# A change to a kernel

A Trainium2 kernel in raw Bass. Each change is traced through the code before it is run; then its result is given, and at the end why.

## The inputs

From the reference program:

~~~python
D_MODEL = 1024
BATCH = 1
SEQ = 256
DEPTH = 1
CHUNK = 64
GMLP_BLOCK = 128
GMLP_GROUPS = 4
GMLP_WIDTH = D_MODEL
GMLP_GROUP_DIM = GMLP_WIDTH // GMLP_GROUPS
SB_HEADS = 16
SB_HEAD_DIM = 64
SB_WIDTH = SB_HEADS * SB_HEAD_DIM
SB_QBLOCK = 128
D_FF = 2816
N_BRANCHES = 2
D_IN = 2 * GMLP_WIDTH + 3 * SB_WIDTH + N_BRANCHES * D_MODEL
EPS = 1e-6
DEPTH_2 = 2
N_MIXERS = 4
HEAD_DIM = 128
GLA_HEADS = 4
GLA_DK = D_MODEL // 2 // GLA_HEADS
GLA_DV = D_MODEL // GLA_HEADS
GLA_GATE_RANK = 16
GLA_GATE_NORMALIZER = 16.0
GLA_COLS = (GLA_HEADS * GLA_DK, GLA_HEADS * GLA_DK, GLA_HEADS * GLA_DV, GLA_HEADS * GLA_DV, GLA_GATE_RANK)
MOBA_HEADS = D_MODEL // HEAD_DIM
MOBA_BLOCK = 256
MOBA_TOPK = 3
MOBA_QCHUNK = 16
MOBA_COLS = (D_MODEL, D_MODEL, D_MODEL)
ROPE_THETA = 500000.0
ROPE_DIM = HEAD_DIM // 4
NEG_INF = -1e30
GDN_HEADS = D_MODEL // HEAD_DIM
GDN_DK = HEAD_DIM
GDN_WIDTH = GDN_HEADS * GDN_DK
GDN_CONV = 4
HGRN_HEADS = 8
HGRN_F_DIM = 128
def setup_inputs(seed=0):
    out = dict(first_inputs(seed))
    for name, value in second_inputs(seed + 1).items():
        if name != "x":
            out[name + "_2"] = value
    return out
def setup_inputs(seed=0):
    import zlib
    import numpy as np
    out = dict(_drawn_inputs(seed))
    spreads = {}
    factors = {'b_gate': 5.086,
     'gmlp_ln_g': 4.105,
     'gmlp_ln_b': 3.698,
     'ff2_norm': 2.933,
     'gla_b_gk_2': 8.0,
     'gla_norm_g_2': 8.0}
    for name, (base, spread) in spreads.items():
        noise = np.random.default_rng([zlib.crc32(name.encode()), seed]).standard_normal(out[name].shape)
        drawn = base * np.exp(spread * noise) if base else spread * noise
        out[name] = __import__('jax').numpy.asarray(drawn.astype(out[name].dtype))
    for name, factor in factors.items():
        out[name] = (out[name] * factor).astype(out[name].dtype)
    return out
~~~

## The kernel

This version passes the check below. Parts that the changes do not touch are left out, as marked.

~~~python
from contextlib import ExitStack
import numpy as np
import concourse.bass as bass
from concourse import mybir
F32 = mybir.dt.float32
FR = mybir.dt.float32r
I32 = mybir.dt.int32
ALU = mybir.AluOpType
ACT = mybir.ActivationFunctionType
AX = mybir.AxisListType.X
P = 128
D = 1024
FF = 2816
NR = 5
NS = 6
# ... lines 16 to 20 left out
FIRST_EPS = 1e-6
LN_EPS = 1e-5
# ... lines 23 to 35 left out
def build(nc, x, ff1_norm, ff1_w_gate, ff1_w_up, ff1_w_down, mix_norm, w_in, b_gate, gmlp_ln_g, gmlp_ln_b,
# ... lines 37 to 40 left out
    with ctx:
        sems = {}
        def S(name):
            if name not in sems:
                sems[name] = ctx.enter_context(nc.semaphore("s_" + name))
            return sems[name]
        def sb(name, shape, dt=F32, where=ctx):
            return where.enter_context(nc.sbuf_tensor(name, shape, dt))
        st = sb("st", [P, 96])
        raw = sb("raw", [P, NR, 1024])
        wh = sb("wh", [P, NS, 1024], FR)
        wl = sb("wl", [P, NS, 1024], FR)
        X = sb("X", [P, 2, D])
        XTH = sb("XTH", [P, 8, 256], FR)
        XTL = sb("XTL", [P, 8, 256], FR)
        gbc = sb("gbc", [P, D])
        bbc = sb("bbc", [P, D])
        SC = sb("SC", [P, 4, 512])
        ident = sb("ident", [P, P])
# ... lines 60 to 67 left out
        ps = ctx.enter_context(nc.psum_tensor("ps", [P, 8, 512], F32))
        SQ = ps[:, 6, :]
        ss = st[:, 0:4]
        rs = st[:, 8:10]
        bn = st[:, 16:40].rearrange("p (t h s) -> p t h s", t=2, h=2)
        mv = st[:, 40:44].rearrange("p (t s) -> p t s", t=2)
        pos_i = st[:, 48:50].bitcast(I32)
# ... lines 75 to 80 stand in the diff
            ffn_tiles["f1"] = (sb("HHf1", [P, 22, 256], FR, phase), sb("HLf1", [P, 22, 256], FR, phase),
                               sb("SGf1", [P, 2, 512], F32, phase), sb("HBf1", [P, 4, 512], F32, phase))
        with ExitStack() as phase:
            Q, K, V, U, VG = [sb(n, [P, 2, D], F32, phase) for n in ("Q", "K", "V", "U", "VG")]
            YAH, YAL, YBH, YBL = [sb(n, [P, 8, 256], FR, phase) for n in ("YAH", "YAL", "YBH", "YBL")]
# ... lines 86 to 89 left out
            SP_ = SC[:, 0:2, :].rearrange("p a n -> p (a n)")[:, 0:768]
# ... lines 91 to 213 left out
        for half in range(2):
# ... lines 215 to 223 left out
        for half in range(2):
# ... lines 225 to 229 left out
        for key in (("la", 0), ("la", 1), "dec"):
# ... lines 231 to 257 left out
        def filled(key):
            return S("filled"), aux_table[key][1]
        def emptied(key):
            sem, count = aux_table[key][3]
            return S(sem), count
        def high(key):
            return S(f"hi{aux_table[key][0]}"), aux_table[key][4]
        def aux4(key):
            return ps[:, aux_bank(key), :].rearrange("p (k n) -> p k n", k=4)
        def rows(t):
            return slice(t * P, (t + 1) * P)
        def cols(half):
            return slice(512 * half, 512 * half + 512)
        def hsl(half):
            return slice(4 * half, 4 * half + 4)
        SCALED = (1, 2, 3)
        def load_chunk(e, j):
            src, n, width, k0 = chunks[j]
            if j >= NR:
                e.wait_ge(S("wl"), j - NR + 1)
# ... lines 278 to 292 stand in the diff
        def pe_last_fill(key, ins):
            pe_seen["fills"] += 1
            assert aux_table[key][1] == pe_seen["fills"], key
            ins.then_inc(S("filled"), 1)
        def pe_wait_free(e, key):
            for sem, count in filter(None, aux_table[key][2]):
                e.wait_ge(S(sem), count)
        def pe_turn(e, key, srcs):
            pe_wait_free(e, key)
            for i, src in enumerate(srcs):
                ins = e.transpose(ps[:, aux_bank(key), i * P:(i + 1) * P], src, ident[:, :])
# ... lines 304 to 311 stand in the diff
        def wait_parts(key_of):
            def wait(e, part, t, kt):
                if kt % 4 == 0:
                    if part == "h":
                        e.wait_ge(*high(key_of(t, kt // 4)))
                    else:
                        e.wait_ge(*emptied(key_of(t, kt // 4)))
# ... lines 319 to 321 left out
        def pe_products(e, name, t, j, lh, ll, wait):
            b, at, end, width, kts = blocks[name]
            s, (_, n, _, k0) = j % NS, chunks[j]
# ... lines 325 to 329 left out
            for c in range(n):
# ... lines 331 to 334 left out
                if t == 0 and c == 0:
                    e.wait_ge(S("wl"), j + 1)
# ... lines 337 to 346 left out
        def pe_gemm(e, name, lh, ll, wait=None, tail=0):
# ... lines 348 to 359 left out
                yield None
        def pe_plain(e, name, lh, ll, wait=None, tail=0, side=()):
            for now in pe_gemm(e, name, lh, ll, wait, tail):
                if now is None:
# ... lines 364 to 369 stand in the diff
        def pe_last(e, name, lh, ll, stage, wait=None, tail=4):
            b, at, end, width, kts = blocks[name]
            for now in pe_gemm(e, name, lh, ll, wait, tail):
                if now == (1, end - at - 1) and stage in FIRST:
                    for t, h in FIRST[stage]:
                        pe_turn_x(e, stage, t, h)
                yield now
        def pe_ffn(e, f, stage, halves):
            HH, HL, SG, HB = ffn_tiles[f]
            def turn_h(cb, n):
                for t in range(2):
                    e.wait_ge(*ev(f"{f}u{512 * cb}", t))
                    pe_turn(e, ("h", f, cb, t), [HB[:, (2 * cb + t) % 4, rows(k)] for k in range(n // P)])
# ... lines 383 to 393 left out
            for now in pe_gemm(e, f"{f}d0", HH, HL, wait_h):
# ... lines 395 to 400 left out
        def pe_mixer(e):
            done = set()
            e.wait_ge(S("const"), CONSTS)
            def run(name, lh=XTH, ll=XTL, wait=None, tail=0, side=()):
# ... lines 405 to 410 left out
            def mix(half):
                for t in range(2):
                    key = ("mix", t, half)
                    pe_wait_free(e, key)
                    e.wait_ge(*emptied("ws"))
# ... lines 416 to 421 left out
            def turn_ya(half):
                for t in range(2):
                    e.wait_ge(*emptied(("mix", t, half)))
# ... lines 425 to 436 left out
            def attention():
# ... lines 438 to 460 left out
                def scores(k):
                    key, m = ("z", k), k % 2
                    pe_wait_free(e, key)
                    e.wait_ge(*emptied(("qk", k)))
# ... lines 465 to 520 left out
            for now in pe_gemm(e, "wb0", YBH, YBL, wait_yb):
# ... lines 522 to 531 left out
            for now in pe_gemm(e, "wo0", YAH, YAL, wait_parts(lambda t, half: ("m", t, half)), 4):
# ... lines 533 to 538 left out
        def pe_gla(e):
# ... lines 540 to 545 left out
            e.wait_ge(S("wl"), at + 1)
# ... lines 547 to 557 left out
            def gates():
# ... lines 559 to 591 left out
                def head_scores(h):
                    key = ("st", h)
                    pe_wait_free(e, key)
                    if h == 0:
                        for t in range(2):
                            e.wait_ge(*emptied(("qdt", t)))
                            e.wait_ge(*emptied(("kit", t)))
# ... lines 599 to 618 left out
                def head_out(h):
# ... lines 620 to 623 left out
                    e.wait_ge(*emptied(("kv", h)))
# ... lines 625 to 651 left out
            for now in pe_gemm(e, "go0", GTH, GTL, wait_parts(lambda t, half: ("o", t, half)), 4):
# ... lines 653 to 656 left out
        def pe_moba(e):
            done, pt, ot = set(), set(), set()
            def heads():
# ... lines 660 to 665 left out
                for i in range(8 + 1):
                    if i < 8:
                        m, key = i % 2, ("mz", i)
                        pe_wait_free(e, key)
                        e.wait_ge(*emptied(("mqk", i)))
# ... lines 671 to 687 left out
            def values():
                for h0 in range(0, 8, 2):
# ... lines 690 to 692 left out
                    if h0 % 4 == 0:
                        for t in range(2):
                            e.wait_ge(*ev(f"mv{h0 // 4}", t))
                    if h0 >= 4:
                        e.wait_ge(S("vl"), h0 // 2 - 1)
                    for h in range(h0, h0 + 2):
                        e.wait_ge(*emptied(("mpt", h)))
# ... lines 700 to 711 left out
            pe_plain(e, "mk0", XTH, XTL)
            done.add("mk0")
            side.append(heads())
            for name in ("mq1", "mk1", "mv0", "mv1"):
                pe_plain(e, name, XTH, XTL, side=side)
# ... lines 717 to 719 left out
            for now in pe_gemm(e, "mo0", OTH, OTL, wait_ot):
                if now is None:
                    advance(side)
                else:
                    while not {2 * now[1], 2 * now[1] + 1} <= ot:
                        advance(side)
            for now in pe_last(e, "mo1", OTH, OTL, 7):
                if now is None:
                    advance(side)
# ... lines 729 to 737 stand in the diff
            pe_gla(e)
            pe_ffn(e, "f3", 5, LAST[5])
            pe_moba(e)
            pe_ffn(e, "f4", 7, LAST[7])
        def act_program(e):
            at_chunk = {"next": 0, "step": 0, "own": 0, "rows": 0, "squares": None}
            def own(ins):
                at_chunk["own"] += 1
                ins.then_inc(S("act"), 1)
                return at_chunk["own"]
            def high_to(last):
                while at_chunk["next"] <= min(last, len(chunks) - 1):
                    j = at_chunk["next"]
                    m = chunks[j][1] * chunks[j][2]
                    if j >= NS:
                        e.wait_ge(S("used"), j - NS + 1)
                    e.wait_ge(S(f"raw{j % NR}"), 16 * (j // NR + 1))
                    e.activation(wh[:, j % NS, 0:m], raw[:, j % NR, 0:m], ACT.Copy).then_inc(S("wh"), 1)
                    at_chunk["next"] += 1
            def more():
                high_to(at_chunk["step"] + LEAD)
            def block(name, tail=0):
# ... lines 760 to 768 left out
                if tail:
                    high_to(end - tail - 1 + LEAD)
                    yield 0
                    for j in range(end - tail, end - 2):
                        high_to(j + LEAD)
# ... lines 774 to 777 left out
                for t in block(name, tail):
                    if t is None:
                        advance(side)
            def split(key, dst, src):
                e.wait_ge(*filled(key))
# ... lines 783 to 788 stand in the diff
                if at_chunk["squares"] is not None:
                    e.wait_ge(*at_chunk["squares"])
                at_chunk["rows"] += half
                ins = e.activation(SQ, X[:, t, cols(half)], ACT.Square, accum_out=ss[:, 2 * t + half:2 * t + half + 1])
                if half == 0:
                    at_chunk["squares"] = (S("act"), own(ins))
                else:
                    ins.then_inc(S("sq"), 1)
                    at_chunk["squares"] = (S("sq"), at_chunk["rows"])
            def tables(name):
                e.preload_act_table_set(name)
            def first_x(stage):
                for r, h in FIRST.get(stage, ()):
                    split_x(stage, r, h)
            def ffn(f, stage, halves, rs_stage, side):
                HH, HL, SG, HB = ffn_tiles[f]
                left = list(halves)
                def split_h(cb, n):
                    for t in range(2):
                        key = ("h", f, cb, t)
                        m = n // P
                        split(key, HH[:, 4 * cb:4 * cb + m, rows(t)], aux4(key)[:, 0:m, :])
                before = None
                for cb, (c0, n) in enumerate(CBS):
                    name = f"{f}g{c0}"
                    steps = 0
                    for t in block(name, 4 if cb == 0 else 0):
# ... lines 816 to 820 left out
                            continue
                        if cb == 0 and t == 0:
                            while left:
                                split_x(stage, *left.pop(0))
# ... lines 825 to 831 stand in the diff
                        if rs_stage:
                            e.wait_ge(S(f"rs{t}"), rs_stage)
                        e.activation(SG[:, t, 0:n], ps[:, bank_of(name, t), 0:n], ACT.Silu,
                                     scale=rs[:, t:t + 1] if rs_stage else 1.0).then_inc(ev(name, t)[0], 1)
# ... lines 836 to 845 left out
                for t in block(f"{f}d1", 5):
                    if t is None:
                        if steps == 0 and f in ("f1", "f2"):
# ... lines 849 to 859 left out
            def rotary():
                ang, a2, a1, a0, al, acc, pr, rd = [a[:, :, :] for a in rot]
                e.wait_ge(S("turns"), 1)
                e.activation(a1, pr, ACT.Sin, scale=6.2831854820251465).then_inc(S("sin"), 1)
                e.wait_ge(S("turns"), 2)
                e.activation(a0, a2, ACT.Sin, scale=6.2831854820251465).then_inc(S("cos"), 1)
# ... lines 866 to 869 left out
            def mixer():
                done = set()
                def plain(name, dst, half, side):
                    for t in block(name):
                        if t is None:
                            advance(side)
                        elif t == 0:
                            e.wait_ge(*product(name, t))
                            e.activation(dst[:, t, cols(half)], ps[:, bank_of(name, t), :], ACT.Copy,
                                         scale=rs[:, t:t + 1]).then_inc(ev(name, t)[0], 1)
                    done.add(name)
                def gelu(name, dst, half, t):
                    e.wait_ge(*product(name, t))
                    e.activation(dst[:, t, cols(half)], ps[:, bank_of(name, t), :], ACT.Gelu,
                                 scale=rs[:, t:t + 1]).then_inc(ev(name, t)[0], 1)
                tables("gelu_and_others")
                for half in range(2):
                    for t in block(f"vg{half}", 4 if half == 0 else 0):
                        if t is None:
                            continue
                        if half == 0 and t == 0:
                            for r, h in LAST[2]:
                                split_x(2, r, h)
                            e.wait_ge(S("xg11"), 2)
                        if half == 0:
                            e.wait_ge(S(f"rs{t}"), 2)
                        gelu(f"vg{half}", VG, half, t)
                def split_ya(half):
                    for t in range(2):
                        key = ("ya", t, half)
                        split(key, YAH[:, hsl(half), rows(t)], aux4(key))
                for t in block("u0"):
                    if t is not None:
                        if t == 0:
                            e.wait_ge(*emptied("ws"))
# ... lines 905 to 914 left out
                for t in block("q0"):
# ... lines 916 to 919 left out
                    elif t == 0:
                        e.wait_ge(*product("q0", 0))
                        e.activation(Q[:, 0, cols(0)], ps[:, bank_of("q0", 0), :], ACT.Copy,
                                     scale=rs[:, 0:1]).then_inc(ev("q0", 0)[0], 1)
# ... lines 924 to 926 left out
                def attention():
                    def copy_pair(k):
                        if k >= 2:
                            e.wait_ge(*filled(("z", k - 2)))
                        e.wait_ge(*filled(("qk", k)))
                        e.activation(QK[:, k % 2, :], ps[:, aux_bank(("qk", k)), :], ACT.Copy).then_inc(
# ... lines 933 to 935 left out
                    for k in range(8 + 1):
# ... lines 937 to 953 left out
                        if k < 8:
                            if k > 0:
                                e.wait_ge(S("spl"), k)
                            e.wait_ge(*emptied(("z", k)))
# ... lines 958 to 969 left out
                        if k < 8:
# ... lines 971 to 973 left out
                            e.activation(SPH[:, :], SP_, ACT.Copy).then_inc(S("sph"), 1)
                        more()
                        yield
                        if k > 0:
                            e.wait_ge(S("y"), k)
                            e.activation(YBH[:, k - 1, :], ps[:, 7, 0:256], ACT.Copy).then_inc(S("yh"), 1)
# ... lines 980 to 1018 left out
            def gla():
                done = set()
                def copy_first(name, dst, at):
                    e.wait_ge(*product(name, 0))
                    e.activation(dst[:, 0, at], ps[:, bank_of(name, 0), :], ACT.Copy).then_inc(ev(name, 0)[0], 1)
# ... lines 1024 to 1034 left out
                def gates():
                    yield
                    for t in range(2):
                        e.wait_ge(*emptied(("la", t)))
# ... lines 1039 to 1045 left out
                    e.wait_ge(*filled("dec"))
                    e.activation(DEC[:, :, :, :].rearrange("p t h c -> p (t h c)"), ps[:, aux_bank("dec"), 0:16],
                                 ACT.Exp).then_inc(emptied("dec")[0], 1)
# ... lines 1049 to 1051 left out
                    for t in range(2):
# ... lines 1053 to 1057 left out
                        e.wait_ge(*filled(("cum", t)))
                        e.activation(E1[:, 0, :], ps[:, b, :], ACT.Exp).then_inc(S("ecum"), 1)
                        e.activation(E1[:, 1, :], ps[:, b, :], ACT.Exp, scale=-1.0).then_inc(
                            emptied(("cum", t))[0], 1)
                        e.wait_ge(*filled(("suf", t)))
                        e.activation(KE[:, t, :], ps[:, b2, :], ACT.Exp).then_inc(emptied(("suf", t))[0], 1)
                        yield
                        for tag, dst in (("qdt", QDT), ("kit", KIT)):
                            e.wait_ge(*filled((tag, t)))
                            e.activation(dst[:, :, rows(t)], aux4((tag, t)), ACT.Copy).then_inc(
                                emptied((tag, t))[0], 1)
                        yield
                    def head_scores(h):
# ... lines 1071 to 1073 left out
                        e.wait_ge(*filled(("kv", h)))
                        e.activation(SS[:, m, 0, :], ps[:, aux_bank(("kv", h)), 0:256], ACT.Copy).then_inc(
# ... lines 1076 to 1107 left out
                for half in range(2):
                    name = f"gg{half}"
                    for t in block(name):
                        if t is None:
                            advance(side)
                        else:
                            e.wait_ge(*product(name, t))
                            e.activation(GG[:, t, cols(half)], ps[:, bank_of(name, t), :], ACT.Silu).then_inc(
# ... lines 1116 to 1125 left out
            def moba():
                done, pt, ot = set(), set(), set()
                parts = (slice(0, P), slice(P, 384))
                def copy_first(name, dst, half):
                    e.wait_ge(*product(name, 0))
                    e.activation(dst[:, 0, cols(half)], ps[:, bank_of(name, 0), :], ACT.Copy).then_inc(
                        ev(name, 0)[0], 1)
                def heads():
                    def copy_head(i):
                        if i >= 2:
                            e.wait_ge(*filled(("mz", i - 2)))
                        e.wait_ge(*filled(("mqk", i)))
                        e.activation(QKT[:, i % 2, :], ps[:, aux_bank(("mqk", i)), :], ACT.Copy).then_inc(
# ... lines 1139 to 1141 left out
                    for i in range(8 + 1):
# ... lines 1143 to 1148 left out
                        if i > 0:
                            key = ("mpt", i - 1)
                            e.wait_ge(*filled(key))
                            e.activation(PT[:, i - 1, :], ps[:, aux_bank(key), 0:384], ACT.Copy).then_inc(
# ... lines 1153 to 1163 left out
                def values():
                    for h0 in range(0, 8, 2):
# ... lines 1166 to 1168 left out
                        e.activation(OTH[:, h0:h0 + 2, :].rearrange("p a n -> p (a n)"), ps[:, 6 + h0 // 2 % 2, :],
                                     ACT.Copy).then_inc(S("vh"), 1)
# ... lines 1171 to 1193 left out
                for j in range(at, end):
                    high_to(j - 1 + LEAD)
                    at_chunk["step"] = j
                    for _ in range(2):
                        while not {2 * (j - at), 2 * (j - at) + 1} <= ot:
                            advance(side)
                    advance(side)
                for t in block("mo1", 4):
                    if t is None:
                        advance(side)
                    elif t == 1:
# ... lines 1205 to 1215 stand in the diff
            tables("silu_and_others")
            ffn("f2", 3, LAST[3], 3, ())
            gla()
            tables("silu_and_others")
            ffn("f3", 5, LAST[5], 0, ())
# ... lines 1221 to 1223 left out
        def dve_program(e):
            at_chunk = {"next": 0, "step": 0, "own": 0}
            def own(ins):
                at_chunk["own"] += 1
                ins.then_inc(S("dv"), 1)
            def wait_own():
                e.wait_ge(S("dv"), at_chunk["own"])
            def low_to(last):
                while at_chunk["next"] <= min(last, len(chunks) - 1):
                    j = at_chunk["next"]
                    m = chunks[j][1] * chunks[j][2]
                    e.wait_ge(S("wh"), j + 1)
                    e.tensor_tensor(wl[:, j % NS, 0:m], raw[:, j % NR, 0:m], wh[:, j % NS, 0:m].bitcast(F32),
                                    ALU.subtract).then_inc(S("wl"), 1)
                    at_chunk["next"] += 1
            def more():
                low_to(at_chunk["step"] + LEAD)
            def block(name, tail=0):
# ... lines 1242 to 1250 left out
                if tail:
                    low_to(end - tail - 1 + LEAD)
                    yield 0
                    for j in range(end - tail, end - 2):
                        low_to(j + LEAD)
# ... lines 1256 to 1262 left out
            def product_of(name, t):
                e.wait_ge(*product(name, t))
                return ps[:, bank_of(name, t), 0:blocks[name][3]]
            def low(key, dst, src, top):
                e.wait_ge(*high(key))
# ... lines 1268 to 1273 stand in the diff
                    low_x(stage, r, h)
            def scaled_x(t, half):
                e.tensor_tensor(SC[:, 2 * t + half, :], X[:, t, cols(half)], gbc[:, cols(half)], ALU.mult).then_inc(
                    S(f"xg{t}{half}"), 1)
            def rms_tail(name, t, half, load):
                e.wait_ge(*ev(name, t))
# ... lines 1280 to 1285 stand in the diff
                    e.scalar_tensor_tensor(X[:, t, cols(half)], X[:, t, cols(half)], rs[:, t:t + 1], gbc[:, cols(half)],
                                           ALU.mult, ALU.mult).then_inc(S(f"xg{t}{half}"), 1)
            def layer_norm(name, t, half, stage):
                e.wait_ge(*ev(name, t))
                own(e.bn_stats(bn[:, t, half, :], X[:, t, cols(half)]))
# ... lines 1291 to 1298 stand in the diff
                                               ALU.subtract, ALU.mult))
                e.wait_ge(S(f"rs{t}"), stage)
                e.wait_ge(S("bbc"), 16 * (stage - 2))
                wait_own()
                for h in range(2):
                    e.scalar_tensor_tensor(X[:, t, cols(h)], X[:, t, cols(h)], rs[:, t:t + 1], bbc[:, cols(h)],
                                           ALU.mult, ALU.add).then_inc(S(f"xg{t}{h}"), 1)
            def residual(name, t, half, stage):
                o = product_of(name, t)
                e.scalar_tensor_tensor(X[:, t, cols(half)], X[:, t, cols(half)], ALPHA, o, ALU.mult, ALU.add).then_inc(
                    ev(name, t)[0], 1)
                layer_norm(name, t, half, stage)
            def ffn(f, stage, halves, side):
# ... lines 1312 to 1319 left out
                for cb, (c0, n) in enumerate(CBS):
                    steps = 0
                    for t in block(f"{f}g{c0}", 4 if cb == 0 else 0):
# ... lines 1323 to 1327 left out
                        while cb == 0 and t == 0 and left:
                            low_x(stage, *left.pop(0))
                    name = f"{f}u{c0}"
                    for t in block(name):
# ... lines 1332 to 1336 left out
                        if stage in SCALED:
                            ins = e.scalar_tensor_tensor(dst, o, rs[:, t:t + 1], SG[:, t, 0:n], ALU.mult, ALU.mult)
                        else:
                            ins = e.tensor_tensor(dst, o, SG[:, t, 0:n], ALU.mult)
                        ins.then_inc(ev(name, t)[0], 1)
                    before = (cb, n)
                def down(half, t):
                    name = f"{f}d{half}"
                    if f in ("f3", "f4"):
# ... lines 1346 to 1351 stand in the diff
                        rms_tail(name, t, half, 1)
                    elif half == 1:
                        full_rms(t)
                steps = 0
# ... lines 1356 to 1364 left out
                for t in block(f"{f}d1", 5):
                    if t is None:
                        if steps == 0 and f == "f1":
# ... lines 1368 to 1374 left out
            def rotary():
# ... lines 1376 to 1408 left out
                e.tensor_tensor(pr, acc, rd, ALU.subtract).then_inc(S("turns"), 1)
# ... lines 1410 to 1414 left out
                e.tensor_tensor(a2, acc, rd, ALU.subtract).then_inc(S("turns"), 1)
# ... lines 1416 to 1421 left out
            def mixer():
                done = set()
                def second(name, dst, half):
                    o = product_of(name, 1)
                    e.tensor_scalar(dst[:, 1, cols(half)], o, rs[:, 1:2], None, ALU.mult).then_inc(ev(name, 1)[0], 1)
# ... lines 1427 to 1433 left out
                def group_norms(half, t):
# ... lines 1435 to 1440 left out
                    for i, c in groups:
                        e.bn_aggr(LNB[:, i, 6:8], LNB[:, i, 0:6]).then_inc(S("lna"), 1)
                    e.wait_ge(S("lna"), 2 * (2 * half + t) + 2)
                    e.wait_ge(S("gbc"), 16 * 2)
# ... lines 1445 to 1450 left out
                    for i, c in groups:
                        ins = e.scalar_tensor_tensor(VG[:, t, c], VG[:, t, c], LNB[:, i, 0:1], bbc[:, c],
# ... lines 1453 to 1465 left out
                e.wait_ge(*filled("ws"))
                e.tensor_copy(WT[:, :, :], aux4("ws")).then_inc(emptied("ws")[0], 1)
                def mixed(half):
                    for t in range(2):
                        key = ("mix", t, half)
                        e.wait_ge(*filled(key))
# ... lines 1472 to 1474 left out
                        for g in range(2):
                            gg = 2 * half + g
                            c = slice(256 * gg, 256 * gg + 256)
                            ins = e.scalar_tensor_tensor(U[:, t, c], ps[:, aux_bank(key), 256 * g:256 * g + 256],
                                                         bs[:, gg:gg + 1], U[:, t, c], ALU.add, ALU.mult)
                        ins.then_inc(emptied(key)[0], 1)
# ... lines 1481 to 1498 left out
                def attention():
                    yield
                    for k in range(8 + 1):
# ... lines 1502 to 1506 left out
                        if k > 0:
# ... lines 1508 to 1512 left out
                            e.tensor_tensor(z[:, :, 256:384], z[:, :, 256:384], second, ALU.subtract).then_inc(
                                S("cumz"), 1)
                        if k < 8:
# ... lines 1516 to 1518 left out
                            e.wait_ge(*filled(key))
                            e.scalar_tensor_tensor(Z[:, k % 2, :].rearrange("p (a n) -> p a n", a=2), ps[:, 4:6, 0:384],
                                                   0.125, neg[:, :].unsqueeze(1).broadcast_to([P, 2, 384]),
                                                   ALU.mult, ALU.add).then_inc(emptied(key)[0], 1)
# ... lines 1523 to 1532 left out
                        if k < 8:
                            e.wait_ge(S("sph"), k + 1)
                            e.tensor_tensor(SPL[:, :], SP_, SPH[:, :].bitcast(F32), ALU.subtract).then_inc(S("spl"), 1)
                        more()
                        yield
                        if k > 0:
                            e.wait_ge(S("yh"), k)
                            e.tensor_tensor(YBL[:, k - 1, :], ps[:, 7, 0:256], YBH[:, k - 1, :].bitcast(F32),
                                            ALU.subtract).then_inc(S("yl"), 1)
# ... lines 1542 to 1546 left out
                def gate(name, dst, half, bias, t):
                    o = product_of(name, t)
                    e.scalar_tensor_tensor(dst[:, t, cols(half)], o, rs[:, t:t + 1], bias[:, cols(half)],
                                           ALU.mult, ALU.add).then_inc(ev(name, t)[0], 1)
# ... lines 1551 to 1617 left out
            def gla():
# ... lines 1619 to 1635 left out
                def gates():
# ... lines 1637 to 1653 left out
                    for t in range(2):
                        e.wait_ge(S("ecum"), t + 1)
                        e.wait_ge(*ev("gq", t))
                        e.scalar_tensor_tensor(QG[:, t, :], QG[:, t, :], 128.0 ** -0.5, E1[:, 0, :],
                                               ALU.mult, ALU.mult).then_inc(S("qd"), 1)
                        e.wait_ge(*emptied(("suf", t)))
                        e.wait_ge(*ev("gk", t))
                        e.tensor_tensor(KE[:, t, :], KG[:, t, :], KE[:, t, :], ALU.mult).then_inc(S("ke"), 1)
                        e.wait_ge(S("ke"), t + 1)
                        e.tensor_tensor(KG[:, t, :], KG[:, t, :], E1[:, 1, :], ALU.mult).then_inc(S("ki"), 1)
                        yield
                        yield
                    def head_scores(h):
# ... lines 1667 to 1670 left out
                        e.wait_ge(*filled(key))
                        e.tensor_scalar(STm[:, m, :, :].rearrange("p a b -> p (a b)"), ps[:, aux_bank(key), 0:P],
                                        BIG, -BIG, ALU.min, ALU.max).then_inc(emptied(key)[0], 1)
                        e.wait_ge(*emptied(key))
                        for t in range(2):
                            for r in (0, 64):
                                ins = e.tensor_tensor(STm[r:r + 64, m, t, :], STm[r:r + 64, m, t, :],
# ... lines 1678 to 1680 left out
                        e.wait_ge(*filled(key))
                        e.wait_ge(S("state0"), h + 1)
                        e.wait_ge(*emptied("dec"))
                        e.scalar_tensor_tensor(SS[:, m, 1, :], SS[:, m, 0, :], DEC[:, 0, h, 1:2], ps[:, 6, 0:256],
                                               ALU.mult, ALU.add).then_inc(S("kv6"), 1)
                        e.wait_ge(S("kv6"), h + 1)
                        e.scalar_tensor_tensor(SS[:, m, 2, :], SS[:, m, 1, :], DEC[:, 1, h, 0:1],
                                               ps[:, aux_bank(key), 256:512], ALU.mult, ALU.add).then_inc(
                            emptied(key)[0], 1)
                    def head_out(h):
                        vs = slice(256 * h, 256 * h + 256)
                        if h == 0:
                            e.wait_ge(S("gbc"), 16 * 6)
                        for t in range(2):
                            i = 4 * t + h
                            e.wait_ge(S("orr"), 2 * h + t + 1)
                            e.scalar_tensor_tensor(O[:, t, vs], ps[:, 7, 256 * t:256 * t + 256], OS[:, i, 1:2],
                                                   gbc[:, vs], ALU.mult, ALU.mult).then_inc(S("og"), 1)
                    def half_out(half):
                        e.wait_ge(S("og"), 4 * half + 4)
                        for t in range(2):
                            e.wait_ge(*ev(f"gg{half}", t))
                            e.tensor_tensor(O[:, t, cols(half)], O[:, t, cols(half)], GG[:, t, cols(half)],
                                            ALU.mult).then_inc(S("oo"), 1)
# ... lines 1705 to 1740 left out
            def moba():
# ... lines 1742 to 1744 left out
                def copy_second(name, dst, half):
                    o = product_of(name, 1)
                    e.tensor_copy(dst[:, 1, cols(half)], o).then_inc(ev(name, 1)[0], 1)
                def rope(name, dst, half, count):
                    v = dst[:, :, cols(half)].rearrange("p t (h d) -> p t h d", h=4)
                    x1, x2 = v[:, :, :, 0:16], v[:, :, :, 16:32]
# ... lines 1751 to 1761 left out
                    for t in range(2):
                        e.tensor_tensor(x1[:, t], r0[:, t], r1[:, t], ALU.subtract)
                        ins = e.tensor_tensor(x2[:, t], r2[:, t], r3[:, t], ALU.add)
                    ins.then_inc(S("rope"), 1)
                def heads():
                    scale = 128.0 ** -0.5
                    yield
                    for i in range(8 + 1):
                        m = i % 2
                        if i < 8:
                            key = ("mz", i)
                            e.wait_ge(*filled(key))
                            if i >= 2:
                                e.wait_ge(*filled(("mpt", i - 2)))
                            e.scalar_tensor_tensor(PR[:, m, :], ps[:, aux_bank(key), 0:384], scale, neg2[:, :],
                                                   ALU.mult, ALU.add).then_inc(emptied(key)[0], 1)
                            e.wait_ge(*emptied(key))
# ... lines 1779 to 1781 left out
                            e.tensor_scalar(mx[:, i, 2:4], mx[:, i, 0:2], -1.0, None, ALU.mult).then_inc(S("mx"), 1)
# ... lines 1783 to 1799 left out
                def values():
                    for h0 in range(0, 8, 2):
# ... lines 1802 to 1805 left out
                        e.tensor_tensor(OTL[:, h0:h0 + 2, :].rearrange("p a n -> p (a n)"), ps[:, 6 + h0 // 2 % 2, :],
                                        top.bitcast(F32), ALU.subtract).then_inc(S("vl"), 1)
# ... lines 1808 to 1836 left out
                for j in range(at, end):
                    low_to(j - 1 + LEAD)
# ... lines 1839 to 1845 left out
                for t in block("mo1", 4):
                    if t is None:
                        advance(side)
                    else:
                        if t == 1:
                            first_x(7)
# ... lines 1852 to 1868 stand in the diff
            ffn("f2", 3, LAST[3], ())
            gla()
            ffn("f3", 5, LAST[5], ())
            moba()
            ffn("f4", 7, LAST[7], ())
        def pool_program(e):
            count = {"const": 0, "own": 0}
# ... lines 1876 to 1884 left out
            def own(ins):
                count["own"] += 1
                ins.then_inc(S("pl"), 1)
                e.wait_ge(S("pl"), count["own"])
            def load_g(src):
                e.dma_start(gbc[:, :], src).then_inc(S("gbc"), 16)
            def load_b(src):
                e.dma_start(bbc[:, :], src).then_inc(S("bbc"), 16)
            def recip_sqrt(dst, src, scale, eps, n):
                own(e.tensor_scalar(dst, src, scale, eps, ALU.mult, ALU.add))
                return e.tensor_tensor(dst, dst, mhalf[:, 0:n], ALU.pow)
            def rms(stage):
                for t in range(2):
                    e.wait_ge(S("sq"), 2 * (stage - 1) + t + 1)
                    own(e.tensor_tensor(rs[:, t:t + 1], ss[:, 2 * t:2 * t + 1], ss[:, 2 * t + 1:2 * t + 2], ALU.add))
                    recip_sqrt(rs[:, t:t + 1], rs[:, t:t + 1], 1.0 / D, FIRST_EPS, 1).then_inc(S(f"rs{t}"), 1)
                    e.wait_ge(S(f"rs{t}"), stage)
# ... lines 1902 to 1908 stand in the diff
            fill(mhalf[:, :], -0.5)
            e.dma_start(pos_i, positions.rearrange("o (t p) -> p (o t)", p=P),
                        allow_slow_non_contiguous=True).then_inc(S("pos"), 16)
            fill(ones[:, :], 1.0)
# ... lines 1913 to 1923 left out
            fill(sufL[:, :], 1.0)
            keep(sufL[:, :], ALU.is_ge, -1, 1, -1, P, 0.0)
            fill(sufL[64:128, 0:64], 0.0)
            fill(chones[:, :], 0.0)
# ... lines 1928 to 1941 stand in the diff
            wraw = U[:, 0, 0:512].rearrange("p (g s) -> p g s", g=4)
            e.dma_start(wraw, gmlp_w_s[0].rearrange("g t s -> t g s")).then_inc(S("wraw"), 16)
            e.dma_start(bs[:, :], gmlp_b_s[0].rearrange("g t -> t g"), allow_slow_non_contiguous=True).then_inc(
                S("bs"), 16)
# ... lines 1946 to 1948 left out
            for half in range(2):
                for t in range(2):
                    i0 = 4 * t + 2 * half
                    e.wait_ge(S("lna"), 2 * (2 * half + t) + 2)
                    recip_sqrt(LNB[:, i0:i0 + 2, 0], LNB[:, i0:i0 + 2, 7], 1.0, FIRST_EPS, 2).then_inc(S("lnr"), 1)
                    e.wait_ge(S("lnr"), 2 * half + t + 1)
            e.wait_ge(S("vgn"), 4)
            load_g(b_gate[0, 0:D].partition_broadcast(P))
            load_b(b_gate[0, D:2 * D].partition_broadcast(P))
# ... lines 1958 to 1967 stand in the diff
            e.dma_start(wgk[:, :], gla_w_gk[0]).then_inc(S("wgk"), 16)
            e.dma_start(bgk[:, :], gla_b_gk[0].partition_broadcast(P)).then_inc(S("bgk"), 16)
            for h in range(4):
                for t in range(2):
                    i = 4 * t + h
                    e.wait_ge(S("osq"), 2 * h + 2)
                    recip_sqrt(OS[:, i, 1:2], OS[:, i, 0:1], 1.0 / 256, FIRST_EPS, 1).then_inc(S("orr"), 1)
                    e.wait_ge(S("orr"), 2 * h + t + 1)
            e.wait_ge(S("og"), 8)
            load_g(ln_g[0, 0].partition_broadcast(P))
# ... lines 1978 to 1984 stand in the diff
        blk = ctx.enter_context(nc.Block())
        blk.sync(lambda e: sp_program(e))
        blk.tensor(lambda e: pe_program(e))
        blk.scalar(lambda e: act_program(e))
        blk.vector(lambda e: dve_program(e))
        blk.gpsimd(lambda e: pool_program(e))
_INS = ["x", "ff1_norm", "ff1_w_gate", "ff1_w_up", "ff1_w_down", "mix_norm", "w_in", "b_gate", "gmlp_ln_g",
        "gmlp_ln_b", "gmlp_w_s", "gmlp_b_s", "w_branch_a", "w_branch_b", "w_out", "ff2_norm", "ff2_w_gate",
        "ff2_w_up", "ff2_w_down", "final_norm", "positions_2", "gla_w_in_2", "gla_w_gk_2", "gla_b_gk_2",
# ... lines 1994 to 2010 left out
~~~

## The check

Each version is built for the chip and then run in the instruction-level simulator with its race detector on. The run must end, and the outputs must be finite and agree with the reference within bounds. A version can fail by a data race, a semaphore race, a deadlock, NaN or inf, wrong values, a read of memory that it has not written, or a refusal by the build. The simulator fills memory that was never written with NaN and refuses most reads of bytes that still belong to an earlier tile.

## Change 1, to the kernel above

~~~diff
--- before.py
+++ after.py
@@ -75,6 +75,7 @@
         posf = st[:, 52:54]
         mhalf = st[:, 56:64]
         chones = st[:, 64:66]
+        gcol = st[:, 72:80]
         ffn_tiles = {}
         with ExitStack() as phase:
             rot = [sb(f"rot{i}", [P, 2, 16], F32, phase) for i in range(8)]
@@ -278,15 +279,16 @@
             e.dma_start(raw[:, j % NR, 0:n * width].rearrange("p (k n) -> p k n", k=n), src).then_inc(
                 S(f"raw{j % NR}"), 16)
         def sp_program(e):
-            e.dma_start(X[:, 0, :], x[0, 0:P, :]).then_inc(S("x0"), 16)
+            e.dma_start(X[:, 0, cols(0)], x[0, 0:P, cols(0)]).then_inc(S("x00"), 16)
             load_chunk(e, 0)
+            e.dma_start(X[:, 0, cols(1)], x[0, 0:P, cols(1)]).then_inc(S("x01"), 16)
             load_chunk(e, 1)
             e.dma_start(X[:, 1, :], x[0, P:2 * P, :]).then_inc(S("x1"), 16)
             for j in range(2, len(chunks)):
                 load_chunk(e, j)
             for t in range(2):
                 for h in range(2):
-                    e.wait_ge(S(f"xg{t}{h}"), 8)
+                    e.wait_ge(S(f"xg{t}{h}"), 7)
                     e.dma_start(out[0, rows(t), cols(h)], X[:, t, cols(h)]).then_inc(S("stored"), 16)
             e.wait_ge(S("stored"), 64)
         pe_seen = {"fills": 0}
@@ -304,8 +306,11 @@
             pe_last_fill(key, ins)
         def pe_turn_x(e, stage, t, half):
             key = ("x", stage, t, half)
-            e.wait_ge(S(f"xg{t}{half}"), stage)
-            if stage in SCALED:
+            if stage == 1:
+                e.wait_ge(S("x1" if t else f"x0{half}"), 16)
+            else:
+                e.wait_ge(S(f"xg{t}{half}"), stage - 1)
+            if stage in SCALED[1:]:
                 pe_turn(e, key, [SC[:, 2 * t + half, rows(i)] for i in range(4)])
             else:
                 pe_turn(e, key, [X[:, t, half * 512 + i * P:half * 512 + (i + 1) * P] for i in range(4)])
@@ -364,6 +369,8 @@
                     advance(side)
         def pe_first(e, name, stage, halves):
             for now in pe_gemm(e, name, XTH, XTL, wait_x(stage), 4):
+                if now == (0, 1) and stage == 1:
+                    pe_turn_x(e, 1, 0, 1)
                 if now == (0, 3):
                     for t, h in halves:
                         pe_turn_x(e, stage, t, h)
@@ -729,9 +736,15 @@
             while side:
                 advance(side)
         def pe_program(e):
+            def idle(n):
+                for _ in range(n):
+                    e.matmul(ps[:, 7, 256:384], ident[:, :], ident[:, :], start=True, stop=True)
             e.wait_ge(S("const"), 2)
-            for h in range(2):
-                pe_turn_x(e, 1, 0, h)
+            idle(3)
+            e.wait_ge(S("grow"), 16)
+            e.transpose(ps[:, 7, 0:8], SC[0:8, 0, 0:P], ident[0:8, 0:8]).then_inc(S("gturn"), 1)
+            pe_turn_x(e, 1, 0, 0)
+            idle(3)
             pe_ffn(e, "f1", 1, [(1, 0), (1, 1)])
             pe_mixer(e)
             pe_ffn(e, "f2", 3, LAST[3])
@@ -783,6 +796,13 @@
                 e.activation(dst, src, ACT.Copy).then_inc(high(key)[0], 1)
             def split_x(stage, t, half):
                 key = ("x", stage, t, half)
+                if stage == 1:
+                    e.wait_ge(*filled(key))
+                    for i in range(4):
+                        k = 4 * half + i
+                        ins = e.activation(XTH[:, k, rows(t)], aux4(key)[:, i, :], ACT.Copy, scale=gcol[:, k:k + 1])
+                    ins.then_inc(high(key)[0], 1)
+                    return
                 split(key, XTH[:, hsl(half), rows(t)], aux4(key))
             def squares(t, half, *updated):
                 e.wait_ge(*updated)
@@ -825,7 +845,7 @@
                             if f == "f1":
                                 for r in range(2):
                                     for h in range(2):
-                                        squares(r, h, S(f"x{r}"), 16)
+                                        squares(r, h, S("x1" if r else f"x0{h}"), 16)
                         e.wait_ge(*product(name, t))
                         if cb > 0:
                             e.wait_ge(*ev(f"{f}u{CBS[cb - 1][0]}", t))
@@ -1205,11 +1225,14 @@
                         first_x(7)
                 while side:
                     advance(side)
-            e.dma_start(gbc[:, :], ff1_norm[0].partition_broadcast(P)).then_inc(S("gbc_first"), 16)
+            e.dma_start(SC[0:8, 0, 0:P], ff1_norm[0].rearrange("(k p) -> k p", p=P)).then_inc(S("grow"), 16)
             tables("silu_and_others")
-            high_to(0)
-            for h in range(2):
-                split_x(1, 0, h)
+            e.wait_ge(S("gturn"), 1)
+            e.activation(gcol, ps[:, 7, 0:8], ACT.Copy).then_inc(S("gcol"), 1)
+            e.wait_ge(S("gcol"), 1)
+            split_x(1, 0, 0)
+            high_to(1)
+            split_x(1, 0, 1)
             high_to(3)
             ffn("f1", 1, [(1, 0), (1, 1)], 1, [rotary_steps()])
             mixer()
@@ -1268,6 +1291,14 @@
                 e.tensor_tensor(dst, src, top.bitcast(F32), ALU.subtract).then_inc(emptied(key)[0], 1)
             def low_x(stage, t, half):
                 key = ("x", stage, t, half)
+                if stage == 1:
+                    e.wait_ge(*high(key))
+                    for i in range(4):
+                        k = 4 * half + i
+                        ins = e.scalar_tensor_tensor(XTL[:, k, rows(t)], aux4(key)[:, i, :], gcol[:, k:k + 1],
+                                                     XTH[:, k, rows(t)].bitcast(F32), ALU.mult, ALU.subtract)
+                    ins.then_inc(emptied(key)[0], 1)
+                    return
                 low(key, XTL[:, hsl(half), rows(t)], aux4(key), XTH[:, hsl(half), rows(t)])
             def first_x(stage):
                 for r, h in FIRST.get(stage, ()):
@@ -1280,6 +1311,11 @@
                 e.wait_ge(S("gbc"), 16 * load)
                 scaled_x(t, half)
             def full_rms(t):
+                e.wait_ge(S("sq"), 6 + t + 1)
+                own(e.tensor_scalar(rs[:, t:t + 1], ss[:, 2 * t:2 * t + 1], ss[:, 2 * t + 1:2 * t + 2], 1.0 / D,
+                                    ALU.add, ALU.mult))
+                wait_own()
+                e.tensor_scalar(rs[:, t:t + 1], rs[:, t:t + 1], FIRST_EPS, None, ALU.add).then_inc(S("mean_square"), 1)
                 e.wait_ge(S("gbc"), 16 * 5)
                 e.wait_ge(S(f"rs{t}"), 4)
                 for half in range(2):
@@ -1291,8 +1327,9 @@
                 if half == 0:
                     return
                 wait_own()
-                e.bn_aggr(mv[:, t, :], st[:, 16 + 12 * t:28 + 12 * t]).then_inc(S("agg"), 1)
-                e.wait_ge(S("agg"), 2 * (stage - 5) + t + 1)
+                own(e.bn_aggr(mv[:, t, :], st[:, 16 + 12 * t:28 + 12 * t]))
+                wait_own()
+                e.tensor_scalar(rs[:, t:t + 1], mv[:, t, 1:2], LN_EPS, None, ALU.add).then_inc(S("agg"), 1)
                 e.wait_ge(S("gbc"), 16 * (stage + 2))
                 for h in range(2):
                     own(e.scalar_tensor_tensor(X[:, t, cols(h)], X[:, t, cols(h)], mv[:, t, 0:1], gbc[:, cols(h)],
@@ -1346,6 +1383,9 @@
                         residual(name, t, half, 6 if f == "f3" else 8)
                         return
                     o = product_of(name, t)
+                    if f == "f1" and half == 0:
+                        for sem in (("x00", "x01") if t == 0 else ("x1",)):
+                            e.wait_ge(S(sem), 16)
                     e.scalar_tensor_tensor(X[:, t, cols(half)], o, 0.5, X[:, t, cols(half)], ALU.mult, ALU.add).then_inc(
                         ev(name, t)[0], 1)
                     if f == "f1":
@@ -1852,17 +1892,9 @@
                         residual("mo1", t, 1, 7)
                 while side:
                     advance(side)
-            e.wait_ge(S("x0"), 16)
-            e.wait_ge(S("gbc_first"), 16)
-            for h in range(2):
-                scaled_x(0, h)
-            low_to(0)
-            for h in range(2):
-                low_x(1, 0, h)
+            low_x(1, 0, 0)
             low_to(1)
-            e.wait_ge(S("x1"), 16)
-            for h in range(2):
-                scaled_x(1, h)
+            low_x(1, 0, 1)
             low_to(3)
             ffn("f1", 1, [(1, 0), (1, 1)], [rotary()])
             mixer()
@@ -1902,7 +1934,7 @@
             def layer_norm(stage):
                 for t in range(2):
                     e.wait_ge(S("agg"), 2 * (stage - 5) + t + 1)
-                    recip_sqrt(rs[:, t:t + 1], mv[:, t, 1:2], 1.0, LN_EPS, 1).then_inc(S(f"rs{t}"), 1)
+                    e.tensor_tensor(rs[:, t:t + 1], rs[:, t:t + 1], mhalf[:, 0:1], ALU.pow).then_inc(S(f"rs{t}"), 1)
                     e.wait_ge(S(f"rs{t}"), stage)
             fill(ident[:, :], 0.0)
             keep(ident[:, :], ALU.not_equal, 0, 1, -1, P, 1.0)
@@ -1928,14 +1960,12 @@
             fill(chones[0:64, 0:1], 1.0)
             fill(chones[64:128, 1:2], 1.0)
             assert count["const"] == CONSTS
-            for t in range(2):
-                for h in range(2):
-                    e.wait_ge(S(f"xg{t}{h}"), 1)
+            e.wait_ge(S("wl"), 8)
             load_g(mix_norm[0].partition_broadcast(P))
             rms(1)
             for t in range(2):
                 for h in range(2):
-                    e.wait_ge(S(f"xg{t}{h}"), 2)
+                    e.wait_ge(S(f"xg{t}{h}"), 1)
             rms(2)
             load_g(gmlp_ln_g[0].rearrange("g c -> (g c)").partition_broadcast(P))
             load_b(gmlp_ln_b[0].rearrange("g c -> (g c)").partition_broadcast(P))
@@ -1958,10 +1988,13 @@
             e.wait_ge(*ev("gb1", 1))
             load_g(ff2_norm[0].partition_broadcast(P))
             rms(3)
+            e.wait_ge(S("xg11"), 2)
+            load_g(final_norm.partition_broadcast(P))
+            for t in range(2):
+                e.wait_ge(S("mean_square"), t + 1)
+                e.tensor_tensor(rs[:, t:t + 1], rs[:, t:t + 1], mhalf[:, 0:1], ALU.pow).then_inc(S(f"rs{t}"), 1)
+                e.wait_ge(S(f"rs{t}"), 4)
             e.wait_ge(S("xg11"), 3)
-            load_g(final_norm.partition_broadcast(P))
-            rms(4)
-            e.wait_ge(S("xg11"), 4)
             e.dma_start(gbc[:, :].rearrange("p (a b) -> p a b", a=4),
                         gla_norm_g[0].partition_broadcast(P).unsqueeze(1).broadcast_to([P, 4, 256])).then_inc(
                 S("gbc"), 16)
@@ -1978,7 +2011,7 @@
             load_b(ln_b[0, 0].partition_broadcast(P))
             layer_norm(5)
             for stage, (i, k) in ((6, (0, 1)), (7, (1, 0)), (8, (1, 1))):
-                e.wait_ge(S("xg11"), stage - 1)
+                e.wait_ge(S("xg11"), stage - 2)
                 load_g(ln_g[i, k].partition_broadcast(P))
                 load_b(ln_b[i, k].partition_broadcast(P))
                 layer_norm(stage)
~~~

### Trace

1. The hunks in order.
- `gcol = st[:, 72:80]`: eight new columns of `st`.
- `sp_program`: x row 0 loads as two halves (`x00`, `x01`), and the final store waits for `xg{t}{h}` at 7 instead of 8.
- `pe_turn_x`: stage 1 waits on `x00`/`x01`/`x1` and transposes X itself; other stages wait for `xg` at `stage - 1`.
- `pe_first`: turn of (1,0,1) at `now == (0, 1)`.
- `pe_program`: `idle` matmuls into bank 7 columns 256:384, and a transpose into bank 7 columns 0:8 with `gturn`.
- `split_x`, `low_x`: stage 1 scales by `gcol` per k.
- ACT `ffn`: `squares` waits on the new names.
- ACT start: DMA of ff1_norm into `SC[0:8, 0, 0:P]` (`grow`), then a copy to `gcol`.
- DVE `full_rms`, `layer_norm`, `down`: epsilon and mean on DVE, `mean_square`, extra x waits.
- DVE start: the stage 1 `scaled_x` calls and their waits go.
- Pool: `layer_norm` is one `pow`; waits become `wl` 8, `xg` 1, `xg11` 2 and 3, `stage - 2`; `rms(4)` is replaced.

2. Does `gcol` collide in `st`? The named views are 0:4, 8:10, 16:40, 40:44, 48:50, 52:54, 56:64 and 64:66. Columns 72:80 lie inside 96 and outside all of these.

3. Is the weight laid out correctly? Row k of `SC[0:8, 0, 0:P]` holds ff1_norm[128k : 128k+128]. The transpose with `ident[0:8, 0:8]` gives [128, 8], so `gcol[p, k]` = norm[128k + p]. `aux4(key)[:, i, :]` holds transposed columns 512·half + 128·i + p of X, and k = 4·half + i, so first trip k = 0, middle k = 4, last k = 7 all pair the right weight. XTL subtracts XTH from the same product. Its only PSUM tensor input is `aux4`; XTH is in SBUF, which VectorE allows. The operands close.

4. Who writes these bytes before their first read? `grow` at 16 precedes the transpose; `gturn` precedes the ACT copy; `gcol` precedes `split_x`; DVE reads `gcol` after `high(key)`, which follows on ACT. `ident` is covered by `const` at 2, as before. Closed.

5. Do the new bank 7 accesses conflict? After `gturn`, ACT reads `ps[:, 7, 0:8]`. PE goes on with `pe_turn_x(e, 1, 0, 0)`, waiting on `x00` and any free-waits of a first fill, then `idle(3)` writes `ps[:, 7, 256:384]`. No printed wait orders that second `idle(3)` behind the ACT copy. The bytes are disjoint, but the Trainium skill's PSUM page counts bank and quadrant rather than address. Four transposes and the x DMA separate the two in time, so an actual overlap depends on the schedule. This stays an open possibility of a bank conflict.

6. Does the split start order hang? ACT runs `split_x(1, 0, 0)`, `high_to(1)`, `split_x(1, 0, 1)`, `high_to(3)`. DVE runs `low_x(1, 0, 0)`, `low_to(1)`, `low_x(1, 0, 1)`, `low_to(3)`. PE fills x(1,0,0), takes step 0, fills x(1,0,1) at (0, 1), then x(1,1,·) at (0, 3). `high_to(1)` needs only raw0 and raw1, with j below NS. Fill order is unchanged, so the assert in `pe_last_fill` holds, and no cycle appears here.

7. The `xg` renumbering must reach every wait. Increments of `xg11` now: the stage 1 `scaled_x(1, h)` on DVE is removed. In `f1`, `down(1, 1)` calls `rms_tail(name, t, half, 1)`, whose single `scaled_x` makes `xg11` = 1. The value 2 comes from stage 3, after the mixer's output, which agrees with the pool: after `rms(3)` it now waits `e.wait_ge(S("xg11"), 2)` where it waited 3. `full_rms` makes 3; the layer norms 5 to 8 make 4, 5, 6, 7, which matches `stage - 2` before each load and the final store's 7.

8. Which printed `xg` waits are there? `pe_turn_x` is changed; the final store is changed; the pool's four places are changed. One more stands in ACT's `mixer()`, under `if half == 0 and t == 0`: after `split_x(2, r, h)` for LAST[2] comes `e.wait_ge(S("xg11"), 2)`. No hunk covers it: ACT hunks end in `ffn` and resume after `moba`. In the old numbering 2 meant that stage 2 was done. In the new numbering it means stage 3.

9. Can ACT get past that wait? At `vg0`, t = 0, `xg11` is 1. The increment to 2 needs DVE's `rms_tail` after the mixer's last block, `wo`. DVE there waits for `product` of that block from PE. PE needs weight chunks: `wl` comes from `low_to`, which waits `S("wh")` at j + 1, and `wh` is incremented only by ACT's `high_to`. ACT is stopped at `vg0` and has issued high parts only as far as LEAD reaches. The same ACT queue also has `gelu("vg0", VG, ...)`, the `q0` copies and the YBH copies still behind the wait, and PE's mixing and attention depend on them. Thus ACT waits on DVE, DVE on PE, and PE on ACT.

10. Could an unseen line raise `xg11` once more before the mixer? All of `rms_tail` that follows the wait on `ev` ends in one `scaled_x`, and `scaled_x` increments once per call. An additional increment would also advance the pool, PE and store counts, all of which agree with one per stage from stage 2. The store's 7 confirms the total: stages 2 to 8.

11. The remaining places, briefly. DVE `full_rms` waits `sq` at 7 + t, the value `rms(4)` used on the pool; `mean_square` at t + 1 orders the `pow`, and `rs{t}` reaches 4 as before. `layer_norm` adds LN_EPS on DVE, `agg` orders the pool's `pow`, and the scalar of the `mv[:, t, 0:1]` pass is still the mean. `f1` half 0 waits on the x DMAs before writing X. The pool's `wl` at 8 comes before loading `gbc`, which nothing uses earlier.

12. Weighing: the stale `e.wait_ge(S("xg11"), 2)` on ACT stops every schedule in the mixer. The bank 7 pair of step 5 comes earlier in time but touches disjoint columns and is spaced by a DMA wait and four transposes, so it is only possible. The forecast is a hang.

Verdict before the run: it deadlocks (chance of passing: 4 in 100).

### Result

The version failed with a data race.

~~~text
PsumBankConflict: PSUM bank conflict (core 0): Activation READ(ps) and the earlier PE WRITE(ps) both use PSUM bank 7, partitions 0-31, and nothing orders them: the earlier instruction is PE instruction #11 and engine Activation is only synchronized with PE instructions through #4.
Prior Instruction I-892 :  PE Matmult out=[dt.float32@ps_set+3840:[[4096, 128], [1, 128]]] in=[dt.float32@ident_set:[[128, 128], [1, 128]], dt.float32@ident_set:[[128, 128], [1, 128]]] start_tensor_calc=True stop_tensor_calc=True tile_size=(128, 128) tile_position=(0, 0) 
Current Instruction I-8271 : ACT Activation wait:S[s_gturn]>=1 out=[dt.float32@st_set+72:[[96, 128], [1, 8]]] in=[dt.float32@ps_set+3584:[[4096, 128], [1, 8]], 0, 1, 0] func=ActivationFunctionType.Copy  update:S[s_gcol]++1
  F
~~~

## Trying a fix

Step 5 found this pair: ACT's `gcol` copy reads bank 7 from 3584, and PE #11, last of the second `idle(3)`, writes at 3840. `gturn` covers PE only through #4. PE needs a `gcol` wait. The stale `xg11` wait of step 8 must become 1.

~~~diff
--- before.py
+++ after.py
@@ -745,4 +745,5 @@
             e.transpose(ps[:, 7, 0:8], SC[0:8, 0, 0:P], ident[0:8, 0:8]).then_inc(S("gturn"), 1)
             pe_turn_x(e, 1, 0, 0)
+            e.wait_ge(S("gcol"), 1)
             idle(3)
             pe_ffn(e, "f1", 1, [(1, 0), (1, 1)])
@@ -911,5 +912,5 @@
                             for r, h in LAST[2]:
                                 split_x(2, r, h)
-                            e.wait_ge(S("xg11"), 2)
+                            e.wait_ge(S("xg11"), 1)
                         if half == 0:
                             e.wait_ge(S(f"rs{t}"), 2)
~~~

The new wait puts the second idle group and every later PE write to bank 7 behind the ACT copy. ACT needs only `gturn`, which PE issued earlier, so no cycle arises. With `xg11` at 1, ACT passes `vg0` once the stage 2 scaling is done, as before the renumbering. The remaining risk is an old `xg` count in a left-out line; a pass is likely. Chance of passing: 77 in 100.

The patched version deadlocked.

~~~text
DeadlockException: Deadlock detected!
simulate(): machine quiescent with 54 timeline(s) still parked — deadlock:
  core 0 I-1000: parked on DeviceAcquire { device: Engine { engine: PE, component: WAIT_STAGE }, role: OTHER, parts: DeviceParts { mask: 65535, mode: 0 } }
  core 0 I-1001: parked on DeviceAcquire { device: Engine { engine: PE, component: WAIT_STAGE }, role: OTHER, parts: DeviceParts { mask: 65535, mode: 0 } }
  core 0 I-1002: parked on DeviceAcquire { device: Engine { engine: PE, component: WAIT_STAGE }, role: OTHER, parts: DeviceParts { mask: 65535, mode: 0 } }
  core 0 I-1004: parked on DeviceAcquire { device: Engine { engine: PE, component: WAIT_STAGE }, role: OTHER, parts: DeviceParts { mask: 65535, mode: 0 } }
  core 0 I-1006: parked on DeviceAcquire { device: Engine { engine: PE, component: WAIT_STAGE }, role: OTHER, parts: DeviceParts { mask: 65535, mode: 0 } }
[cut]
~~~

### A second try, on top of the first

The race is gone, so its cause was right; the `gcol` wait adds no cycle. A fault that it hid now shows. The message is cut and prints only PE instructions parked on WAIT_STAGE, I-1000 to I-1006, about 110 numbers behind I-892, so likely early in `f1`. Change 1 made the pool wait `e.wait_ge(S("wl"), 8)` before `rms(1)`. ACT, at t = 0 of the first `f1` block, waits for `rs0` at 1, which `rms(1)` gives. By then it ran `high_to(3)` and, from `block` with 4 chunks and tail 4, `high_to(LEAD - 1)`; the eighth high part would need LEAD of 8, unlikely with NS = 6. `low_to` follows `wh`, so `wl` cannot reach 8: pool, DVE and ACT wait in a ring. The pool needs a count reached earlier; both engines' start lines guarantee 4.

~~~diff
--- before.py
+++ after.py
@@ -1962,5 +1962,5 @@
             fill(chones[64:128, 1:2], 1.0)
             assert count["const"] == CONSTS
-            e.wait_ge(S("wl"), 8)
+            e.wait_ge(S("wl"), 4)
             load_g(mix_norm[0].partition_broadcast(P))
             rms(1)
~~~

ACT's `high_to(3)` and DVE's `low_to(3)` stand before `ffn("f1", ...)`, so `wl` reaches 4 without `rs0`, and the ring opens. Nothing reads `gbc` before `rms_tail`, which waits for `gbc` at 16, so the earlier load meets no reader. The fills and the renumbered `xg` counts later in the mixer have not run yet; a stale count in a left-out line is the main risk. A pass is more likely than not. Chance of passing: 80 in 100.

The patched version passed the check.

The run confirms that all three edits together pass; the patched version was not run on a chip. They cure both faults that the runs showed. The `gcol` wait gives up the overlap of the second `idle(3)` with the ACT copy. The count of 4 still holds the `gbc` load back until the low parts of four weight chunks are made. The ring was inferred with `LEAD` and parts of `block` left out; the run bears out the count, the only line that differs between the two tries, but not each link of the ring. The `xg11` edit was not tested alone.

## Why change 1 failed

The Trainium skill's PSUM page keeps engines apart by bank and 32-partition quadrant, even on disjoint columns. Before the change PE had no idle matmuls and ACT no `gcol` copy.

A wait's count must be reachable without what stands behind it. The pool used to wait there for `xg` at 1, which DVE's start lines gave without `rs0`.

A chip is exposed too: the PSUM page says simultaneous access raises an error and spoils reads.

The trace in hindsight. Step 5 found the pair, with the right banks and columns, then left it as a possibility because "Four transposes and the x DMA separate the two in time". That was the false step: the check asks whether anything orders two accesses. Elapsed instructions supply no order, and `x00` may already have landed. Step 12 then ranked a mixer hang above a conflict that stands near the start of the kernel.

Steps 7 to 9 on ACT's `e.wait_ge(S("xg11"), 2)` fit the code: the first `scaled_x` now makes `xg11` 1. The patched version waits for 1. That hang itself never showed in a run, since the conflict ended the first run and the later runs already waited for 1.

Step 11 was too quick with the pool's `e.wait_ge(S("wl"), 8)`: it weighed only the `gbc` load. `rms(1)` also stands behind that wait, and ACT waits for `rs0` in block `f1g0` ahead of its later `high_to` calls. The deadlock of the first try and the pass of the second, which changed only this count to 4, show that 8 was out of reach. Why it was rests on `LEAD`, whose value is not printed.

To carry over. When filler matmuls are added to a PSUM bank that another engine reads or writes, find the wait that orders them with that access, by bank and quadrant; intervening instructions and disjoint columns do not count. When a wait's count is changed, list what stands behind the wait and check that the count can be reached without it.
